# Fox attention: probability-transpose buffer doubled by parity, and the values step delayed by one slot in the schedule

A Trainium2 kernel in raw Bass, reviewed for correctness before it was run.

## The reference

~~~python
import jax, jax.numpy as jnp
from jax import lax
import numpy as np
D_MODEL = 1024
BATCH = 1
SEQ = 1024
DEPTH = 1
FOX_HEAD_DIM = 64
FOX_WIDTH = D_MODEL // 2
FOX_HEADS = FOX_WIDTH // FOX_HEAD_DIM
Q_BLOCK = 128
MLSTM_HEADS = 4
MLSTM_WIDTH = D_MODEL // 2
MLSTM_HEAD_DIM = MLSTM_WIDTH // MLSTM_HEADS
CONV_WIDTH = 4
CHUNK = 128
D_FF = -(-8 * D_MODEL // (3 * 256)) * 256
EPS = 1e-6
IN_SPLIT_SIZES = (
    FOX_WIDTH, FOX_WIDTH, FOX_WIDTH, FOX_HEADS,
    MLSTM_WIDTH, MLSTM_WIDTH, MLSTM_WIDTH, MLSTM_HEADS, MLSTM_HEADS,
    MLSTM_WIDTH,
    D_MODEL, D_MODEL,
)
IN_WIDTH = sum(IN_SPLIT_SIZES)
kernel_name = 'fox_mlstm_gated_hybrid_block'
def rms_norm(x, g):
    xf = x.astype(jnp.float32)
    y = xf * lax.rsqrt(jnp.mean(xf * xf, axis=-1, keepdims=True) + EPS)
    return (y * g.astype(jnp.float32)).astype(x.dtype)
def head_layer_norm(x, g):
    B, S, H, d = x.shape
    xf = x.astype(jnp.float32)
    mu = jnp.mean(xf, axis=-1, keepdims=True)
    xc = xf - mu
    y = xc * lax.rsqrt(jnp.mean(xc * xc, axis=-1, keepdims=True) + EPS)
    return y.reshape(B, S, H * d) * g.astype(jnp.float32)
def causal_conv_silu(u, w, b):
    S = u.shape[1]
    up = jnp.pad(u, ((0, 0), (CONV_WIDTH - 1, 0), (0, 0)))
    y = b + sum(w[j] * up[:, j:j + S] for j in range(CONV_WIDTH))
    return jax.nn.silu(y)
def fox_attention(q, k, v, logf):
    B, S, H, d = q.shape
    nb = S // Q_BLOCK
    scale = d ** -0.5
    c = jnp.cumsum(logf, axis=1).transpose(0, 2, 1)
    q_blocks = q.reshape(B, nb, Q_BLOCK, H, d).transpose(1, 0, 2, 3, 4)
    c_blocks = c.reshape(B, H, nb, Q_BLOCK).transpose(2, 0, 1, 3)
    k_pos = jnp.arange(S)
    def block(args):
        qi, ci, bi = args
        s = jnp.einsum('bqhd,bkhd->bhqk', qi, k).astype(jnp.float32) * scale
        s = s + ci[..., :, None] - c[:, :, None, :]
        q_pos = bi * Q_BLOCK + jnp.arange(Q_BLOCK)
        s = jnp.where(k_pos[None, :] <= q_pos[:, None], s, -jnp.inf)
        p = jax.nn.softmax(s, axis=-1).astype(v.dtype)
        return jnp.einsum('bhqk,bkhd->bqhd', p, v)
    out = lax.map(block, (q_blocks, c_blocks, jnp.arange(nb)))
    return out.transpose(1, 0, 2, 3, 4).reshape(B, S, H, d)
def mlstm_chunkwise(q, k, v, logi, logf):
    B, S, H, d = q.shape
    nc = S // CHUNK
    f32 = jnp.float32
    def to_chunks(t):
        return t.astype(f32).reshape(B, nc, CHUNK, H, -1).transpose(1, 0, 3, 2, 4)
    qc = to_chunks(q)
    kc = to_chunks(k) * (d ** -0.5)
    vc = to_chunks(v)
    ic = to_chunks(logi[..., None])[..., 0]
    fc = to_chunks(logf[..., None])[..., 0]
    causal = jnp.tril(jnp.ones((CHUNK, CHUNK), dtype=bool))
    def step(carry, inp):
        C, n, m = carry
        qi, ki, vi, li, lf = inp
        b = jnp.cumsum(lf, axis=-1)
        a = b + m[..., None]
        D = jnp.where(causal, b[..., :, None] - b[..., None, :] + li[..., None, :], -jnp.inf)
        m_t = jnp.maximum(a, jnp.max(D, axis=-1))
        w_inter = jnp.exp(a - m_t)
        w_intra = jnp.exp(D - m_t[..., None])
        s = jnp.einsum('bhtd,bhsd->bhts', qi, ki) * w_intra
        num = w_inter[..., None] * jnp.einsum('bhvk,bhtk->bhtv', C, qi) + jnp.einsum('bhts,bhsv->bhtv', s, vi)
        den = w_inter * jnp.einsum('bhk,bhtk->bht', n, qi) + jnp.sum(s, axis=-1)
        h = num / jnp.maximum(jnp.abs(den), jnp.exp(-m_t))[..., None]
        m_new = m_t[..., -1]
        w_state = jnp.exp(b[..., -1:] - b + li - m_new[..., None])
        decay = jnp.exp(b[..., -1] + m - m_new)
        C_new = decay[..., None, None] * C + jnp.einsum('bhs,bhsv,bhsk->bhvk', w_state, vi, ki)
        n_new = decay[..., None] * n + jnp.einsum('bhs,bhsk->bhk', w_state, ki)
        return (C_new, n_new, m_new), h
    init = (jnp.zeros((B, H, d, d), f32), jnp.zeros((B, H, d), f32), jnp.zeros((B, H), f32))
    _, h = lax.scan(step, init, (qc, kc, vc, ic, fc))
    return h.transpose(1, 0, 3, 2, 4).reshape(B, S, H, d)
def hybrid_mixer(x, g_mix, w_in, b_fox_f, g_q_fox, g_k_fox, conv_w, conv_b,
                 b_mlstm_i, b_mlstm_f, g_mlstm_h, w_fox_out, w_mlstm_out, w_o):
    B, S, _ = x.shape
    h = rms_norm(x, g_mix)
    proj = h @ w_in
    split_points = [int(p) for p in np.cumsum(IN_SPLIT_SIZES)[:-1]]
    (qa, ka, va, fa, qb, kb, vb, ib, fb, ob, ga, gb) = jnp.split(proj, split_points, axis=-1)
    qa = rms_norm(qa.reshape(B, S, FOX_HEADS, FOX_HEAD_DIM), g_q_fox)
    ka = rms_norm(ka.reshape(B, S, FOX_HEADS, FOX_HEAD_DIM), g_k_fox)
    va = va.reshape(B, S, FOX_HEADS, FOX_HEAD_DIM)
    logf_a = jax.nn.log_sigmoid((fa + b_fox_f).astype(jnp.float32))
    ya = fox_attention(qa, ka, va, logf_a).reshape(B, S, FOX_WIDTH)
    qkb = causal_conv_silu(jnp.concatenate([qb, kb], axis=-1), conv_w, conv_b)
    qb, kb = jnp.split(qkb, 2, axis=-1)
    qb = qb.reshape(B, S, MLSTM_HEADS, MLSTM_HEAD_DIM)
    kb = kb.reshape(B, S, MLSTM_HEADS, MLSTM_HEAD_DIM)
    vb = vb.reshape(B, S, MLSTM_HEADS, MLSTM_HEAD_DIM)
    logi_b = (ib + b_mlstm_i).astype(jnp.float32)
    logf_b = jax.nn.log_sigmoid((fb + b_mlstm_f).astype(jnp.float32))
    hb = mlstm_chunkwise(qb, kb, vb, logi_b, logf_b)
    yb = (head_layer_norm(hb, g_mlstm_h) * jax.nn.sigmoid(ob.astype(jnp.float32))).astype(x.dtype)
    merged = jax.nn.sigmoid(ga) * (ya @ w_fox_out) + jax.nn.sigmoid(gb) * (yb @ w_mlstm_out)
    return merged @ w_o
def swiglu_ffn(x, g_ffn, w_gate, w_up, w_down):
    h = rms_norm(x, g_ffn)
    return (jax.nn.silu(h @ w_gate) * (h @ w_up)) @ w_down
def setup_inputs(seed: int = 0) -> dict:
    key = jax.random.key(seed)
    ks = jax.random.split(key, 20)
    def nrm(k, shape, scale):
        return jax.random.normal(k, shape, jnp.float32) * scale
    return {
        'x': nrm(ks[0], (BATCH, SEQ, D_MODEL), 1.0),
        'g_mix': 1.0 + nrm(ks[1], (DEPTH, D_MODEL), 0.02),
        'w_in': nrm(ks[2], (DEPTH, D_MODEL, IN_WIDTH), D_MODEL ** -0.5),
        'b_fox_f': jnp.linspace(1.0, 4.0, FOX_HEADS)[None, :] + nrm(ks[3], (DEPTH, FOX_HEADS), 0.01),
        'g_q_fox': 1.0 + nrm(ks[4], (DEPTH, FOX_HEAD_DIM), 0.02),
        'g_k_fox': 1.0 + nrm(ks[5], (DEPTH, FOX_HEAD_DIM), 0.02),
        'conv_w': nrm(ks[6], (DEPTH, CONV_WIDTH, 2 * MLSTM_WIDTH), CONV_WIDTH ** -0.5),
        'conv_b': nrm(ks[7], (DEPTH, 2 * MLSTM_WIDTH), 0.01),
        'b_mlstm_i': nrm(ks[8], (DEPTH, MLSTM_HEADS), 0.1),
        'b_mlstm_f': jnp.linspace(3.0, 6.0, MLSTM_HEADS)[None, :] + nrm(ks[9], (DEPTH, MLSTM_HEADS), 0.01),
        'g_mlstm_h': 1.0 + nrm(ks[10], (DEPTH, MLSTM_WIDTH), 0.02),
        'w_fox_out': nrm(ks[11], (DEPTH, FOX_WIDTH, D_MODEL), FOX_WIDTH ** -0.5),
        'w_mlstm_out': nrm(ks[12], (DEPTH, MLSTM_WIDTH, D_MODEL), MLSTM_WIDTH ** -0.5),
        'w_o': nrm(ks[13], (DEPTH, D_MODEL, D_MODEL), D_MODEL ** -0.5),
        'g_ffn': 1.0 + nrm(ks[14], (DEPTH, D_MODEL), 0.02),
        'w_gate': nrm(ks[15], (DEPTH, D_MODEL, D_FF), D_MODEL ** -0.5),
        'w_up': nrm(ks[16], (DEPTH, D_MODEL, D_FF), D_MODEL ** -0.5),
        'w_down': nrm(ks[17], (DEPTH, D_FF, D_MODEL), D_FF ** -0.5),
    }
def reference(x, g_mix, w_in, b_fox_f, g_q_fox, g_k_fox, conv_w, conv_b, b_mlstm_i, b_mlstm_f,
              g_mlstm_h, w_fox_out, w_mlstm_out, w_o, g_ffn, w_gate, w_up, w_down):
    for l in range(DEPTH):
        x = x + hybrid_mixer(x, g_mix[l], w_in[l], b_fox_f[l], g_q_fox[l], g_k_fox[l], conv_w[l], conv_b[l],
                             b_mlstm_i[l], b_mlstm_f[l], g_mlstm_h[l], w_fox_out[l], w_mlstm_out[l], w_o[l])
        x = x + swiglu_ffn(x, g_ffn[l], w_gate[l], w_up[l], w_down[l])
    return x
_drawn_inputs = setup_inputs
def setup_inputs(seed=0):
    import zlib
    import numpy as np
    out = dict(_drawn_inputs(seed))
    spreads = {}
    factors = {'g_mix': 3.843,
     'g_q_fox': 8.0,
     'g_k_fox': 8.0,
     'conv_b': 64.0,
     'b_mlstm_i': 64.0,
     'g_mlstm_h': 8.0,
     'g_ffn': 4.064}
    for name, (base, spread) in spreads.items():
        noise = np.random.default_rng([zlib.crc32(name.encode()), seed]).standard_normal(out[name].shape)
        drawn = base * np.exp(spread * noise) if base else spread * noise
        out[name] = __import__('jax').numpy.asarray(drawn.astype(out[name].dtype))
    for name, factor in factors.items():
        out[name] = (out[name] * factor).astype(out[name].dtype)
    return out
~~~

## The kernel before

This version passed the check below.

Parts that the change does not touch are left out, as marked.

~~~python
from contextlib import ExitStack
import numpy as np
import concourse.bass as bass
from concourse import mybir
F32 = mybir.dt.float32
F32R = mybir.dt.float32r
BF16 = mybir.dt.bfloat16
ACT = mybir.ActivationFunctionType
ALU = mybir.AluOpType
AX_X = mybir.AxisListType.X
P = 128
SEQ = 1024
D_MODEL = 1024
KT = D_MODEL // P
TT = SEQ // P
HALF = SEQ // 2
FOX_HEADS, FOX_DIM = 8, 64
FOX_WIDTH = FOX_HEADS * FOX_DIM
PAIRS = FOX_HEADS // 2
ML_HEADS, ML_DIM = 4, 128
ML_WIDTH = ML_HEADS * ML_DIM
CHUNK = 128
CHUNKS = SEQ // CHUNK
TAPS = 4
D_FF = 2816
FT = D_FF // P
EPS = 1e-6
MASKED = -1e30
LOWEST = -3e38
COL = {}
_at = 0
for _name, _width in (("qa", FOX_WIDTH), ("ka", FOX_WIDTH), ("va", FOX_WIDTH), ("fa", FOX_HEADS),
                      ("qb", ML_WIDTH), ("kb", ML_WIDTH), ("vb", ML_WIDTH), ("ib", ML_HEADS), ("fb", ML_HEADS),
                      ("ob", ML_WIDTH), ("ga", D_MODEL), ("gb", D_MODEL)):
    COL[_name] = _at
    _at += _width
IN_WIDTH = _at
ROW_FA, ROW_IB, ROW_FB = 0, 32, 64
GATE_ROWS = ROW_FB + ML_HEADS
RING = 3
U_GATES = 0
U_VALUES = 1
U_FOX = U_VALUES + 8
FOX_UNITS = 6
U_ML = U_FOX + PAIRS * FOX_UNITS
ML_UNITS = 3
ML_STEPS = CHUNKS // 2
U_MERGE = U_ML + ML_STEPS * ML_UNITS
U_FFN = U_MERGE + 2 * KT
U_END = U_FFN + 3 * FT
assert U_FOX % RING == 0 and FOX_UNITS % RING == 0 and ML_UNITS % RING == 0 and U_MERGE % RING == 0
G_IN_FOX = PAIRS
N_TAPS_COLS = TAPS + 1
N_CONST = 13
def raw_count(n, rounds):
    return n // RING + (1 if n % RING else 0) + rounds
def ml_stores(q, j):
    before = 4 + 2 * PAIRS
    return before + 2 * q + (j == 2) if j % 2 == 0 else before + q
TURN_GAP, VALUES_GAP = 3, 6
ATTEND_AFTER = 20
def fox_schedule():
    def half(j, h):
        return ([("unit", j)] if h == 0 else []) + [("dense", j, h, a, a + 1) for a in range(24)] + [("half", j, h)]
    def then(j, h, x, xh):
        steps = half(j, h)
        return steps[:7] + [("norm", x, xh)] + steps[7:] + [("parts", x, xh)]
    head = half(0, 0) + then(0, 1, 0, 0) + then(1, 0, 0, 1) + then(1, 1, 1, 0) + then(2, 0, 1, 1)
    rest = half(2, 1) + [e for j in (3, 4, 5) for h in (0, 1) for e in half(j, h)]
    steps = 2 * TT
    attend, gap = [[("scores", 0), ("exp", 0), ("scores", 1), ("exp", 1)]], [0]
    for s in range(steps):
        group = [("turn", s, 0)]
        if s + 2 < steps:
            group.append(("scores", s + 2))
        if s // 2 >= 4:
            if s + 2 >= steps:
                attend.append(group)
                gap.append(TURN_GAP)
                group = []
            group.append(("turn", s, 1))
        if s + 2 < steps:
            group.append(("exp", s + 2))
        attend += [group, [("values", s)]]
        gap += [TURN_GAP, VALUES_GAP if s // 2 >= 4 else TURN_GAP + 1]
    n_mm = sum(e[0] == "dense" for e in rest)
    out, seen, used, later = [], 0, 0, []
    for e in rest:
        if e[0] == "dense":
            while used < len(attend) and sum(gap[:used + 1]) * (n_mm - ATTEND_AFTER) <= (seen - ATTEND_AFTER) * sum(gap):
                out += attend[used]
                used += 1
            while later and seen >= later[0][0]:
                out.append(later.pop(0)[1])
            seen += 1
        out.append(e)
        if e[0] == "half" and e[1] in (2, 3) and e[2] == 1:
            later += [(seen + 5 * n, ("conv", e[1], n)) for n in range(TAPS)] + [(seen + 21, ("silu", e[1]))]
    assert not later
    return head + out + [x for a in attend[used:] for x in a]
def ml_schedule():
    steps = [("kq", 0), ("num", 0), ("state", 0), ("kq", 1), ("out", 0), ("num", 1), ("flip", 0), ("state", 1),
             ("out", 1), ("flip", 1)]
    at = [0, 18, 34, 54, 58, 74, 84, 90, 104, 138]
    out, seen = [], 0
    for j in range(ML_UNITS):
        for h in (0, 1):
            if h == 0:
                out.append(("unit", j))
            for a in range(24):
                while at and at[0] <= seen:
                    out.append(steps.pop(0))
                    at.pop(0)
                out.append(("dense", j, h, a, a + 1))
                seen += 1
            out.append(("half", j, h))
    return out + steps
def turn_fill(s, part):
    i = s // 2
    return (s if i < 4 else 8 + 2 * (s - 8)) + part
FILLS = turn_fill(2 * TT - 1, 1) + 1
ML_STEP_COUNT = {"kq": 5, "num": 7, "state": 4, "out": 7, "flip": 1}
ML_SETUP = 3
ML_OFFSET = {}
ML_V_STEPS = 0
# ... lines 126 to 129 left out
Y_BANKS = (4, 5, 7, 6, 2, 3, 4, 5)
X_START = 16
DOWN_START = 16
def ml_at(q, kind, c, steps):
    return ML_SETUP + ML_V_STEPS * q + ML_OFFSET[kind, c] + steps
def hybrid_block(nc, x, g_mix, w_in, b_fox_f, g_q_fox, g_k_fox, conv_w, conv_b, b_mlstm_i, b_mlstm_f,
                 g_mlstm_h, w_fox_out, w_mlstm_out, w_o, g_ffn, w_gate, w_up, w_down, out):
# ... lines 137 to 139 left out
    d_qk = nc.dram_tensor("d_qk", (2 * ML_HEADS, P, SEQ), F32, kind="Internal").ap()
    d_v = nc.dram_tensor("d_v", (TT, P, ML_WIDTH), F32, kind="Internal").ap()
    d_ob = nc.dram_tensor("d_ob", (ML_HEADS, P, SEQ), F32, kind="Internal").ap()
    d_g = nc.dram_tensor("d_g", (2 * KT, P, SEQ), F32, kind="Internal").ap()
    d_c = nc.dram_tensor("d_c", (4, FOX_HEADS, SEQ), F32R, kind="Internal").ap()
    d_m = nc.dram_tensor("d_m", (2, ML_HEADS, SEQ), F32, kind="Internal").ap()
# ... lines 146 to 149 left out
    with ExitStack() as ctx:
        def sb(name, shape, dt=F32, where=ctx):
            return where.enter_context(nc.sbuf_tensor(name, shape, dt))
        def sem(name):
            return ctx.enter_context(nc.semaphore(name))
# ... lines 155 to 177 left out
        def chunk_buffers(n, where):
            return (sb(f"qc{n}", [P, ML_HEADS, CHUNK], where=where), sb(f"kc{n}", [P, ML_HEADS, CHUNK], where=where),
                    sb(f"vc{n}", [P, ML_HEADS, ML_DIM + 1], where=where),
                    sb(f"m_rows{n}", [P, 2, ML_HEADS, CHUNK], where=where),
                    sb(f"oc{n}", [P, ML_HEADS, CHUNK], where=where))
        with ExitStack() as early:
            X0 = sb("X0", [P, TT, D_MODEL], where=early)
            scale0 = sb("scale0", [P, TT, P], where=early)
            dump0 = sb("dump0", [P, 4, D_MODEL], where=early)
        with ExitStack() as gates:
            V = sb("V", [P, TT, FOX_WIDTH], where=gates)
# ... lines 189 to 195 left out
            shift = sb("shift", [GATE_ROWS, SEQ], where=gates)
            wi_em = sb("wi_em", [GATE_ROWS, 2, SEQ], where=gates)
            m_prev = sb("m_prev", [GATE_ROWS, CHUNKS], where=gates)
        with ExitStack() as mid:
            sb("fox_V", [P, TT, FOX_WIDTH], where=mid)
            QHL = sb("QHL", [P, 2, SEQ], F32R, where=mid)
            KHH = sb("KHH", [P, 2, SEQ], F32R, where=mid)
            Y = sb("Y", [P, TT, FOX_WIDTH], where=mid)
            QHC = sb("QHC", [P, 2, SEQ], F32R, where=mid)
            KLC = sb("KLC", [P, 2, SEQ], F32R, where=mid)
        with ExitStack() as mlo:
            sb("ml_before_", [P, 6, 2 * SEQ], where=mlo)
            YB = sb("YB", [P, ML_HEADS, SEQ], where=mlo)
        with ExitStack() as mlp:
            chunk1 = chunk_buffers(1, mlp)
            state = sb("state", [P, ML_HEADS, ML_DIM + 1], where=mlp)
            HN = sb("HN", [P, ML_WIDTH], where=mlp)
        with ExitStack() as late:
            X = sb("X", [P, TT, D_MODEL], where=late)
            scale = sb("scale", [P, TT, P], where=late)
            dump = sb("dump", [P, 4, D_MODEL], where=late)
        big = ctx.enter_context(nc.sbuf_tensor("big_region", [P, 2 * TT * D_MODEL], F32))
        with ExitStack() as fox:
            stage = sb("stage", [P, 2, SEQ], where=fox)
            sq = sb("sq", [P, HALF], where=fox)
            root = sb("root", [P, HALF], where=fox)
            prob = sb("prob", [P, 2, SEQ], where=fox)
            probT = sb("probT", [P, TT, P], where=fox)
            qk_raw = sb("qk_raw", [P, 2, SEQ], where=fox)
            conv_in = sb("conv_in", [P, TAPS - 1 + SEQ], where=fox)
            conv_acc = sb("conv_acc", [P, SEQ], where=fox)
        with ExitStack() as gates2:
            sb("gates_before_", [P, 3, SEQ], where=gates2)
            c_parts = sb("c_parts", [FOX_HEADS, 4, SEQ], F32R, where=gates2)
        with ExitStack() as mlt:
            sb("ml_stage_", [P, 2, SEQ], where=mlt)
            decay = sb("decay", [P, ML_HEADS, CHUNK], where=mlt)
            qs = sb("qs", [P, ML_HEADS, CHUNK], where=mlt)
            sw = sb("sw", [P, ML_HEADS, CHUNK], where=mlt)
            kw = sb("kw", [P, ML_HEADS, ML_DIM], where=mlt)
            hb = sb("hb", [P, ML_HEADS, ML_DIM], where=mlt)
            hsq = sb("hsq", [P, ML_HEADS, ML_DIM], where=mlt)
            sb("ml_probT_", [P, TT, P], where=mlt)
            chunk0 = chunk_buffers(0, mlt)
        with ExitStack() as fin:
            A_hi = sb("A_hi", [P, 3, SEQ], F32R, where=fin)
            A_lo = sb("A_lo", [P, 3, SEQ], F32R, where=fin)
            sg = sb("sg", [P, 2, SEQ], where=fin)
        qc, kc, vc, m_rows, oc = zip(chunk0, chunk1)
        PS = ctx.enter_context(nc.psum_tensor("PS", [P, 8, HALF], F32))
        def score_row(s):
            bank = 2 + 2 * (s % 2)
            return PS[:, bank:bank + 2, :].rearrange("p b n -> p (b n)")[:, 0:(s // 2 + 1) * P]
        x_in = [sem(f"x_in{t}") for t in range(TT)]
        gains_in = sem("gains_in")
        const_in = sem("const_in")
        table_in = sem("table_in")
        const_set = sem("const_set")
        cols_set = sem("cols_set")
        gate_zero = sem("gate_zero")
        gate_raw = sem("gate_raw")
        w_raw = [sem(f"w_raw{s}") for s in range(RING)]
        w_first = sem("w_first")
# ... lines 259 to 290 left out
        probT_set = [sem("probT_set0"), sem("probT_set1")]
        y_mm = sem("y_mm")
        rinv_set = sem("rinv_set")
        y_set = sem("y_set")
        conv_step = sem("conv_step")
        tanh_set = sem("tanh_set")
# ... lines 297 to 329 left out
        def _(pe):
# ... lines 331 to 398 left out
            with pe.Fori(0, PAIRS) as p:
                for step in fox_steps:
# ... lines 401 to 411 left out
                    elif kind == "norm":
# ... lines 413 to 415 left out
                        pe.matmul(PS[:, 2 + 2 * q_or_k + h, :], head_mean[:], sq[:], start=True,
                                  stop=True).then_inc(mean_mm, 1)
                    elif kind == "scores":
                        s, = at
                        i, hd = divmod(s, 2)
# ... lines 421 to 426 left out
                        if s >= 2:
                            pe.wait_ge(prob_set, 2 * TT * p + s - 1)
                        rows = slice(0, (FOX_DIM + 4, P)[hd])
                        passes = ((QHL[:, hd, i * P:(i + 1) * P], KHH[:, hd, :]),
                                  (QHC[rows, hd, i * P:(i + 1) * P], KLC[rows, hd, :]))
# ... lines 432 to 436 left out
                            for first, (query, key) in zip((True, False), passes):
                                last = pe.matmul(dst, query, key[:, part:part + n], start=first,
                                                 stop=not (first or diagonal))
                            if diagonal:
                                last = pe.matmul(PS[:, bank + part // HALF, n - P:n], ident_bf[:], mask_bf[:],
                                                 start=False, stop=True)
                        last.then_inc(score_mm, 1)
                    elif kind == "turn":
                        s, part = at
                        if part == 0:
                            pe.wait_ge(prob_set, 2 * TT * p + s + 1)
                        if part:
                            pe.wait_ge(probT_set[0], 2 * TT * p + s + 1)
                        elif s > 8:
                            pe.wait_ge(probT_set[1], TT * p + s - 8)
                        elif s:
                            pe.wait_ge(probT_set[0], 2 * TT * p + s)
                        for b in range(4 * part, min(4 * part + 4, s // 2 + 1)):
                            last = pe.transpose(PS[:, 6, (b % 4) * P:(b % 4 + 1) * P],
                                                prob[:, s % 2, b * P:(b + 1) * P], ident[:])
                        last.then_inc(prob_turn, 1)
                    elif kind == "values":
                        s, = at
                        i, hd = divmod(s, 2)
                        pe.wait_ge(probT_set[0], 2 * TT * p + s + 1)
                        if i >= 4:
                            pe.wait_ge(probT_set[1], TT * p + s - 7)
                        if s:
                            pe.wait_ge(y_set, 2 * TT * p + s)
                        for b in range(i + 1):
                            head = bass.ds(p * P + hd * FOX_DIM, FOX_DIM)
                            last = pe.matmul(PS[:, 7, 0:FOX_DIM], probT[:, b, :], V[:, b, head],
                                             start=b == 0, stop=b == i)
                        last.then_inc(y_mm, 1)
            pe.wait_ge(ml_v, ML_SETUP)
            with pe.Fori(0, ML_STEPS) as q:
                for step in ml_steps:
                    kind, *at = step
                    if kind == "unit":
                        j, = at
                        pe.wait_ge(w_lo, U_ML + ML_UNITS * q + j + 1)
                    elif kind == "dense":
                        j, h, a, b = at
                        done = 2 * FOX_UNITS * PAIRS + 2 * ML_UNITS * q + 2 * j + h
                        if a == 0:
                            pe.wait_ge(tile_out, done + 1)
                        last = dense(h, j % RING, h, a, b)
                        if b == 24:
                            last.then_inc(tile_mm, 1)
                    elif kind == "kq":
                        c, = at
                        if c == 0:
                            pe.wait_ge(ml_v, ML_SETUP + ML_V_STEPS * q)
                        for which in (0, 1):
                            pe.wait_ge(chunk_in[which][c], 16 * (q + 1))
                        for h in range(ML_HEADS):
                            pe.transpose(PS[:, 6, h * P:(h + 1) * P], kc[c][:, h, :], ident[:])
                        for h in range(ML_HEADS):
                            last = pe.matmul(PS[:, 2, h * P:(h + 1) * P], kc[c][:, h, :], qc[c][:, h, :],
                                             start=True, stop=True)
                        last.then_inc(kq_mm, 1)
                    elif kind == "num":
                        c, = at
# ... lines 500 to 575 left out
            pe.sem_inc(down_mm, DOWN_START)
            with pe.Fori(0, 2) as r:
                for i in range(3):
                    n = U_MERGE + 2 * i + 1
# ... lines 580 to 613 left out
            for h in range(2):
                dense(2 + h, (U_FFN + 1) % RING, h, 0, 24).then_inc(gu_mm, 1)
            with pe.Fori(0, FT // 2 - 1) as r:
                for i in range(2):
                    n = U_FFN + 3 * i + 2
# ... lines 619 to 626 left out
        def _(act):
# ... lines 628 to 691 left out
            with act.Fori(0, PAIRS) as p:
                for step in fox_steps:
# ... lines 694 to 698 left out
                    elif kind == "half":
# ... lines 700 to 708 left out
                        elif j < 4:
# ... lines 710 to 712 left out
                            act.activation(conv_in[:, TAPS - 1 + h * HALF:TAPS - 1 + (h + 1) * HALF],
                                           PS[:, h, :], ACT.Copy).then_inc(tile_out, 1)
                        else:
                            if h == 0:
                                act.wait_ge(stored[j % 2], 16 * (4 + 2 * p + 1))
                            act.wait_ge(tile_mm, n + 3)
                            act.activation(stage[:, j % 2, tokens], PS[:, h, :], ACT.Tanh,
                                           scale=0.5).then_inc(tile_out, 1)
                    elif kind == "norm":
                        x_, h = at
                        if x_ or h:
                            act.wait_ge(qk_norm, 4 * p + 2 * x_ + h)
                        act.wait_ge(mean_mm, 4 * p + 2 * x_ + h + 1)
                        act.activation(root[:], PS[:, 2 + 2 * x_ + h, :], ACT.Sqrt,
                                       bias=eps_col[:]).then_inc(root_set, 1)
                    elif kind == "parts":
                        x_, h = at
                        tokens = slice(h * HALF, (h + 1) * HALF)
                        act.wait_ge(qk_norm, 4 * p + 2 * x_ + h + 1)
                        upper, lower = slice(0, FOX_DIM), slice(FOX_DIM, P)
                        for dst, to, frm in ((QHL, upper, upper), (QHL, lower, lower), (QHC, upper, upper),
                                             (QHC, lower, lower)) if x_ == 0 else \
                                            ((KHH, upper, upper), (KHH, lower, lower), (KHH, lower, upper),
                                             (KHH, upper, lower)):
                            act.activation(dst[to, int(frm is lower), tokens], qk_raw[frm, x_, tokens],
                                           ACT.Copy).then_inc(qk_hi, 1)
                    elif kind == "silu":
                        j, = at
                        act.wait_ge(stored[j % 2], 16 * (4 + 2 * p))
                        act.wait_ge(conv_step, 4 * (2 * p + j - 2) + 4)
                        act.activation(stage[:, j % 2, :], conv_acc[:], ACT.Tanh, scale=0.5).then_inc(tanh_set, 1)
                    elif kind == "turn" and at[1] == 0:
                        s = at[0]
                        n = min(4, s // 2 + 1)
                        if s:
                            act.wait_ge(y_mm, 2 * TT * p + s)
                        act.wait_ge(prob_turn, FILLS * p + turn_fill(s, 0) + 1)
                        act.activation(probT[:, 0:n, :].rearrange("p b q -> p (b q)"), PS[:, 6, 0:n * P],
                                       ACT.Copy).then_inc(probT_set[0], 1)
                    elif kind == "exp":
                        s, = at
                        length = (s // 2 + 1) * P
                        if s >= 2:
                            act.wait_ge(prob_turn, FILLS * p + turn_fill(s - 2, int((s - 2) // 2 >= 4)) + 1)
                            act.wait_ge(rinv_set, 2 * TT * p + s - 1)
                        act.wait_ge(nmax_set, 2 * TT * p + s + 1)
                        act.activation(prob[:, s % 2, 0:length], score_row(s), ACT.Exp, bias=nmax[:, s % 2:s % 2 + 1],
                                       accum_out=psumrow[:, s % 2:s % 2 + 1]).then_inc(prob_set, 1)
            with act.Fori(0, ML_STEPS) as q:
                for step in ml_steps:
                    kind, *at = step
                    if kind == "unit":
                        j, = at
                        act.wait_ge(tile_mm, 2 + 2 * FOX_UNITS * PAIRS + 2 * ML_UNITS * q + 2 * j)
                        split(U_ML + j + 2, ML_UNITS // RING * q)
                    elif kind == "half":
                        j, h = at
                        n = 2 * FOX_UNITS * PAIRS + 2 * ML_UNITS * q + 2 * j + h
                        if h == 0:
                            act.wait_ge(stored[j % 2], 16 * ml_stores(q, j))
                        act.wait_ge(tile_mm, n + 3)
                        act.activation(stage[:, j % 2, h * HALF:(h + 1) * HALF], PS[:, h, :], ACT.Tanh,
                                       scale=0.5).then_inc(tile_out, 1)
                    elif kind == "kq":
                        c, = at
                        act.wait_ge(ml_v, ml_at(q, "kq", c, 2))
                        act.activation(decay[:], decay[:], ACT.Exp).then_inc(decay_set, 1)
                    elif kind == "out":
                        c, = at
# ... lines 782 to 784 left out
            for b in range(2):
                for h in range(2):
                    for i in range(4):
                        n = 4 * h + i
                        if b == 0:
                            act.wait_ge(turned, 2 * KT + n + 1)
                            src = PS[:, Y_BANKS[n], :]
                        else:
                            src = YB[:, i, h * HALF:(h + 1) * HALF]
                        act.activation(actT_hi[:, 4 * b + i, h * HALF:(h + 1) * HALF], src,
# ... lines 795 to 806 left out
            merge_hi(0, 0, 1)
            with act.Fori(0, 2) as r:
                for i in range(3):
                    m = 3 * r + i + 1
# ... lines 811 to 845 left out
            def ffn_tile(m, n, rounds, a_slot):
# ... lines 847 to 854 left out
                for h in range(2):
                    glu_hi(m, h, a_slot)
            with act.Fori(0, FT // 2 - 1) as r:
                for i in range(2):
                    at = 3 * i + 2
# ... lines 860 to 863 left out
        def _(dve):
# ... lines 865 to 887 left out
            for hd in range(2):
                at = slice(hd * FOX_DIM, (hd + 1) * FOX_DIM)
                dve.memset(head_mean[at, at], 1.0 / FOX_DIM).then_inc(cols_set, 1)
            dve.wait_ge(const_set, 8)
            scale_diagonals(0, 0, scale0)
# ... lines 893 to 895 left out
            dve.wait_ge(const_in, 16 * N_CONST)
            dve.tensor_scalar(g_qk[:, 0:1], g_qk[:, 0:1], FOX_DIM ** -0.5, None, ALU.mult).then_inc(cols_set, 1)
            dve.tensor_scalar(g_ml[:], g_ml[:], 0.5, None, ALU.mult).then_inc(cols_set, 1)
            ml = slice(ROW_FB, ROW_FB + ML_HEADS)
# ... lines 900 to 947 left out
            for i, rows_of in enumerate((QHC, KLC)):
                whole = rows_of[:].bitcast(F32)
                dve.memset(whole[FOX_DIM:FOX_DIM + 4, 0, :], 1.0).then_inc(ones_set, 1)
                dve.memset(whole[0:FOX_DIM, 1, :], 0.0).then_inc(ones_set, 1)
                dve.wait_ge(ones_set, 3 * i + 2)
                dve.memset(whole[0:4, 1, :], 1.0).then_inc(ones_set, 1)
            with dve.Fori(0, PAIRS) as p:
                for step in fox_steps:
# ... lines 956 to 959 left out
                    elif kind == "half":
# ... lines 961 to 965 left out
                        if j == 4:
                            dve.tensor_scalar(stage[:, j % 2, :], stage[:, j % 2, :], 1.0, g_ml[:, bass.ds(p, 1)],
                                              ALU.add, ALU.mult).then_inc(tile_set, 1)
                        else:
                            dve.tensor_scalar(stage[:, j % 2, :], stage[:, j % 2, :], 0.5, 0.5, ALU.mult,
                                              ALU.add).then_inc(tile_set, 1)
                    elif kind == "conv":
# ... lines 973 to 975 left out
                        if n == 0:
                            dve.wait_ge(tile_out, 2 * FOX_UNITS * p + 2 * j + 4)
                            dve.tensor_scalar(conv_acc[:], conv_in[:, tap:tap + SEQ], taps[:, tile, tap].opt(),
                                              taps[:, tile, TAPS].opt(), ALU.mult, ALU.add).then_inc(conv_step, 1)
                        else:
                            dve.wait_ge(conv_step, 4 * (2 * p + j - 2) + n)
                            dve.scalar_tensor_tensor(conv_acc[:], conv_in[:, tap:tap + SEQ],
# ... lines 983 to 991 left out
                                                 root[:], ALU.mult, ALU.mult).then_inc(qk_norm, 1)
                    elif kind == "parts":
                        x_, h = at
                        tokens = slice(h * HALF, (h + 1) * HALF)
                        for hd in range(2):
                            rows = slice(hd * FOX_DIM, (hd + 1) * FOX_DIM)
                            other = slice((1 - hd) * FOX_DIM, (2 - hd) * FOX_DIM)
                            hi = (QHL, KHH)[x_][rows, hd, tokens].bitcast(F32)
                            dst = KLC[rows, hd, tokens] if x_ else QHL[other, hd, tokens]
                            dve.wait_ge(qk_hi, 16 * p + 8 * x_ + 4 * h + hd + 1)
                            dve.tensor_tensor(dst, qk_raw[rows, x_, tokens], hi,
                                              ALU.subtract).then_inc(qk_set, 1)
                    elif kind == "silu":
                        j, = at
                        n = 2 * p + j - 2
                        dve.wait_ge(tanh_set, n + 1)
                        dve.scalar_tensor_tensor(stage[:, j % 2, :], stage[:, j % 2, :], 1.0, conv_acc[:], ALU.add,
                                                 ALU.mult).then_inc(conv_mul, 1)
                        dve.wait_ge(conv_mul, n + 1)
                        dve.tensor_scalar(stage[:, j % 2, :], stage[:, j % 2, :],
                                          0.5 if j == 2 else 0.5 * ML_DIM ** -0.5, None,
                                          ALU.mult).then_inc(tile_set, 1)
                    elif kind == "scores":
                        s, = at
                        dve.wait_ge(score_mm, 2 * TT * p + s + 2)
                        dve.tensor_reduce(nmax[:, s % 2:s % 2 + 1], score_row(s), AX_X, ALU.max,
                                          negate=True).then_inc(nmax_set, 1)
                    elif kind == "turn":
                        s, part = at
                        n = s // 2 + 1 - 4
                        if part == 0:
                            dve.wait_ge(prob_set, 2 * TT * p + s + 1)
                            dve.reciprocal(rinv[:, s % 2:s % 2 + 1],
                                           psumrow[:, s % 2:s % 2 + 1]).then_inc(rinv_set, 1)
                        else:
                            dve.wait_ge(y_mm, 2 * TT * p + s)
                            dve.wait_ge(prob_turn, FILLS * p + turn_fill(s, 1) + 1)
                            dve.tensor_copy(probT[:, 4:4 + n, :].rearrange("p b q -> p (b q)"),
                                            PS[:, 6, 0:n * P]).then_inc(probT_set[1], 1)
                    elif kind == "values":
                        s, = at
                        i, hd = divmod(s, 2)
                        n = 2 * TT * p + s
                        dve.wait_ge(rinv_set, n + 1)
                        dve.wait_ge(y_mm, n + 1)
                        dve.tensor_scalar(Y[:, i, bass.ds(p * P + hd * FOX_DIM, FOX_DIM)], PS[:, 7, 0:FOX_DIM],
                                          rinv[:, hd:hd + 1], None, ALU.mult).then_inc(y_set, 1)
            for c in range(2):
                dve.memset(vc[c][:, :, ML_DIM:ML_DIM + 1], 1.0).then_inc(ml_v, 1)
            dve.memset(state[:].rearrange("p h n -> p (h n)"), 0.0).then_inc(ml_v, 1)
            with dve.Fori(0, ML_STEPS) as q:
                for step in ml_steps:
                    kind, *at = step
                    if kind == "unit":
                        j, = at
                        split(U_ML + j + 2, ML_UNITS // RING * q)
                        continue
                    if kind == "half":
                        j, h = at
                        if h:
                            dve.wait_ge(tile_out, 2 * FOX_UNITS * PAIRS + 2 * ML_UNITS * q + 2 * j + h + 3)
                            dve.tensor_scalar(stage[:, j % 2, :], stage[:, j % 2, :], 0.5, 0.5, ALU.mult,
                                              ALU.add).then_inc(tile_set, 1)
                        continue
                    if kind == "dense":
                        continue
                    c, = at
                    chunk = bass.ds(2 * q + c, 1)
                    def step_done(n, kind=kind, c=c):
# ... lines 1061 to 1131 left out
            def piece_lo(b, h, i):
                n = 4 * h + i
                tokens = slice(h * HALF, (h + 1) * HALF)
                src = YB[:, i, tokens] if b else PS[:, Y_BANKS[n], :]
                dve.wait_ge(act_hi, 2 * KT + 8 * b + n + 1)
                dve.tensor_tensor(actT_lo[:, 4 * b + i, tokens], src, actT_hi[:, 4 * b + i, tokens].bitcast(F32),
# ... lines 1138 to 1187 left out
            for t in range(TT):
                dve.wait_ge(x_in[t], 32)
            with dve.Fori(0, 2) as r:
                for i in range(3):
                    merge_tile(3 * r + i + 1, U_MERGE + 2 * i + 1, 2 * r, (i + 1) % 3)
# ... lines 1193 to 1218 left out
            def ffn_tile(m, n, rounds, a_slot):
# ... lines 1220 to 1230 left out
                a_lo_part(KT + m, 1, a_slot, 1)
            with dve.Fori(0, FT // 2 - 1) as r:
                for i in range(2):
                    at = 3 * i + 2
# ... lines 1235 to 1239 left out
        def _(sp):
# ... lines 1241 to 1252 left out
            for b, name in enumerate(("va", "vb")):
                for u in range(4):
# ... lines 1255 to 1258 left out
                    sp.dma_start(W_raw[:, n % RING, :].rearrange("p (k n) -> p k n", k=2),
                                 src.rearrange("(k p) n -> p k n", p=P)).then_inc(w_raw[n % RING], 16)
            with sp.Fori(0, PAIRS) as p:
                for j, name in enumerate(("qa", "ka", "qb", "kb", "ob", "ga")):
                    load(U_FOX + FOX_UNITS * p + j, j % RING, w_cols(w_in, P * p + COL[name]))
            with sp.Fori(0, ML_STEPS) as q:
                for j in range(ML_UNITS):
                    col = COL["ga"] + P * G_IN_FOX + P * ML_UNITS * q + P * j
# ... lines 1267 to 1282 left out
            for t in range(TT):
                sp.dma_start(X[:, t, :], x_tiles[t]).then_inc(x_in[t], 16)
            with sp.Fori(0, 2) as r:
                for i in range(3):
                    n = U_MERGE + 6 * r + 2 * i + 3
# ... lines 1288 to 1291 left out
            load(U_FFN + 1, (U_FFN + 1) % RING, w_cols(w_up, 0))
            with sp.Fori(0, FT // 2 - 1) as r:
                for i in range(2):
                    n = U_FFN + 6 * r + 3 * i + 2
# ... lines 1296 to 1310 left out
        def _(pool):
# ... lines 1312 to 1332 left out
            consts = (
                [(gate_bias[row:row + n, :], b[0].rearrange("(p a) -> p a", a=1))
                 for row, b, n in ((ROW_FA, b_fox_f, FOX_HEADS), (ROW_IB, b_mlstm_i, ML_HEADS),
                                   (ROW_FB, b_mlstm_f, ML_HEADS))]
                + [(g_qk[hd * FOX_DIM:(hd + 1) * FOX_DIM, i:i + 1], g[0].rearrange("(p a) -> p a", a=1))
                   for i, g in enumerate((g_q_fox, g_k_fox)) for hd in range(2)]
                + [(g_ml[:], g_mlstm_h[0].rearrange("(k p) -> p k", p=P))]
# ... lines 1340 to 1366 left out
            def load_c(p):
                wait(score_mm, 2 * TT * p + 1)
                for hd, q_row in enumerate((FOX_DIM, 0)):
                    for i, rows_of in enumerate((QHC, KLC)):
                        rows = slice(q_row + 2 * i, q_row + 2 * i + 2)
                        pool.dma_start(rows_of[rows, hd:hd + 1, :],
                                       d_c[2 * i:2 * i + 2, bass.ds(2 * p + hd, 1), :]).then_inc(c_in[i], 16)
            def store_tile(p, n):
                wait(tile_set, 4 * p + n + 1)
                store(one((d_qk, d_qk, d_ob, d_g)[n], p + ML_HEADS if n == 1 else p), n % 2)
            def load_chunk(n, c):
                tok = bass.ds(CHUNK * n, CHUNK)
# ... lines 1379 to 1387 left out
            def load_o(n, c):
                pool.dma_start(oc[c][:], d_ob[:, :, bass.ds(CHUNK * n, CHUNK)].rearrange("h p t -> p h t"))\
                    .then_inc(chunk_in[5][c], 16)
            with pool.Fori(0, PAIRS - 1) as p:
                load_c(p)
                for n in range(4):
# ... lines 1394 to 1427 left out
            def load_g(m):
                for i in range(2):
                    pool.dma_start(sg[:, i, :], one(d_g, m + KT * i)).then_inc(g_in[i], 16)
            with pool.Fori(0, ML_STEPS - 1) as q:
                ml_stage(q, True)
            ml_stage(ML_STEPS - 1, False)
            pool.wait_ge(stored[0], 16 * ml_stores(ML_STEPS, 0))
            pool.wait_ge(stored[1], 16 * ml_stores(ML_STEPS, 1))
            with pool.Fori(1, KT) as m:
                wait(a_lo, 2 * m)
                load_g(m)
            split(U_FFN)
            split(U_FFN + 1)
_INS = ["x", "g_mix", "w_in", "b_fox_f", "g_q_fox", "g_k_fox", "conv_w", "conv_b", "b_mlstm_i", "b_mlstm_f",
        "g_mlstm_h", "w_fox_out", "w_mlstm_out", "w_o", "g_ffn", "w_gate", "w_up", "w_down"]
def kernel(**inputs):
# ... lines 1444 to 1447 left out
    for name in _INS:
        a = np.ascontiguousarray(inputs[name])
        arrays[f"in_{name}"] = a
        args.append(nc.dram_tensor(f"in_{name}", a.shape, F32, kind="ExternalInput").ap())
    out = nc.dram_tensor("out", (1, SEQ, D_MODEL), F32, kind="ExternalOutput").ap()
# ... lines 1453 to 1456 left out
~~~

## The change

The attention loop gets a second transposed-probability buffer, so that one row block can be transposed and drained while the previous block's product with V is still outstanding. `fox_schedule` now issues `values(s-1)` after the transposes of step `s`, which gives ScalarE and VectorE time to evacuate bank 6 before TensorE needs the result. The second buffer takes no new space, because it lies over `sq` and `root`, which only the norm steps at the head of each pair use. The waits on `y_mm` are relaxed by one step, and a `y_set` wait protects `rinv` under the new order.

~~~diff
--- before.py
+++ after.py
@@ -56,9 +56,9 @@
     return n // RING + (1 if n % RING else 0) + rounds
 def ml_stores(q, j):
     before = 4 + 2 * PAIRS
     return before + 2 * q + (j == 2) if j % 2 == 0 else before + q
-TURN_GAP, VALUES_GAP = 3, 6
+TURN_GAP, VALUES_GAP = 3, 4
 ATTEND_AFTER = 20
 def fox_schedule():
     def half(j, h):
         return ([("unit", j)] if h == 0 else []) + [("dense", j, h, a, a + 1) for a in range(24)] + [("half", j, h)]
@@ -68,22 +68,16 @@
     head = half(0, 0) + then(0, 1, 0, 0) + then(1, 0, 0, 1) + then(1, 1, 1, 0) + then(2, 0, 1, 1)
     rest = half(2, 1) + [e for j in (3, 4, 5) for h in (0, 1) for e in half(j, h)]
     steps = 2 * TT
     attend, gap = [[("scores", 0), ("exp", 0), ("scores", 1), ("exp", 1)]], [0]
-    for s in range(steps):
-        group = [("turn", s, 0)]
-        if s + 2 < steps:
-            group.append(("scores", s + 2))
-        if s // 2 >= 4:
-            if s + 2 >= steps:
-                attend.append(group)
-                gap.append(TURN_GAP)
-                group = []
-            group.append(("turn", s, 1))
-        if s + 2 < steps:
-            group.append(("exp", s + 2))
-        attend += [group, [("values", s)]]
-        gap += [TURN_GAP, VALUES_GAP if s // 2 >= 4 else TURN_GAP + 1]
+    for s in range(steps + 1):
+        if s < steps:
+            attend.append([("turn", s, 0)] + ([("scores", s + 2)] if s + 2 < steps else []))
+            gap.append(TURN_GAP)
+        group = ([("turn", s, 1)] if 4 <= s // 2 < TT else []) + ([("exp", s + 2)] if s + 2 < steps else []) \
+            + ([("values", s - 1)] if s else [])
+        attend.append(group)
+        gap.append(VALUES_GAP if s // 2 >= 4 else TURN_GAP)
     n_mm = sum(e[0] == "dense" for e in rest)
     out, seen, used, later = [], 0, 0, []
     for e in rest:
         if e[0] == "dense":
@@ -223,8 +217,12 @@
             probT = sb("probT", [P, TT, P], where=fox)
             qk_raw = sb("qk_raw", [P, 2, SEQ], where=fox)
             conv_in = sb("conv_in", [P, TAPS - 1 + SEQ], where=fox)
             conv_acc = sb("conv_acc", [P, SEQ], where=fox)
+        with ExitStack() as fox2:
+            sb("fox_before_", [P, 2, SEQ], where=fox2)
+            probT_odd = sb("probT_odd", [P, TT, P], where=fox2)
+        probT = (probT, probT_odd)
         with ExitStack() as gates2:
             sb("gates_before_", [P, 3, SEQ], where=gates2)
             c_parts = sb("c_parts", [FOX_HEADS, 4, SEQ], F32R, where=gates2)
         with ExitStack() as mlt:
@@ -464,9 +462,9 @@
                         if s:
                             pe.wait_ge(y_set, 2 * TT * p + s)
                         for b in range(i + 1):
                             head = bass.ds(p * P + hd * FOX_DIM, FOX_DIM)
-                            last = pe.matmul(PS[:, 7, 0:FOX_DIM], probT[:, b, :], V[:, b, head],
+                            last = pe.matmul(PS[:, 7, 0:FOX_DIM], probT[s % 2][:, b, :], V[:, b, head],
                                              start=b == 0, stop=b == i)
                         last.then_inc(y_mm, 1)
             pe.wait_ge(ml_v, ML_SETUP)
             with pe.Fori(0, ML_STEPS) as q:
@@ -743,12 +741,12 @@
                         act.activation(stage[:, j % 2, :], conv_acc[:], ACT.Tanh, scale=0.5).then_inc(tanh_set, 1)
                     elif kind == "turn" and at[1] == 0:
                         s = at[0]
                         n = min(4, s // 2 + 1)
-                        if s:
-                            act.wait_ge(y_mm, 2 * TT * p + s)
+                        if s >= 2:
+                            act.wait_ge(y_mm, 2 * TT * p + s - 1)
                         act.wait_ge(prob_turn, FILLS * p + turn_fill(s, 0) + 1)
-                        act.activation(probT[:, 0:n, :].rearrange("p b q -> p (b q)"), PS[:, 6, 0:n * P],
+                        act.activation(probT[s % 2][:, 0:n, :].rearrange("p b q -> p (b q)"), PS[:, 6, 0:n * P],
                                        ACT.Copy).then_inc(probT_set[0], 1)
                     elif kind == "exp":
                         s, = at
                         length = (s // 2 + 1) * P
@@ -1019,15 +1017,17 @@
                     elif kind == "turn":
                         s, part = at
                         n = s // 2 + 1 - 4
                         if part == 0:
+                            if s >= 2:
+                                dve.wait_ge(y_set, 2 * TT * p + s - 1)
                             dve.wait_ge(prob_set, 2 * TT * p + s + 1)
                             dve.reciprocal(rinv[:, s % 2:s % 2 + 1],
                                            psumrow[:, s % 2:s % 2 + 1]).then_inc(rinv_set, 1)
                         else:
-                            dve.wait_ge(y_mm, 2 * TT * p + s)
+                            dve.wait_ge(y_mm, 2 * TT * p + s - 1)
                             dve.wait_ge(prob_turn, FILLS * p + turn_fill(s, 1) + 1)
-                            dve.tensor_copy(probT[:, 4:4 + n, :].rearrange("p b q -> p (b q)"),
+                            dve.tensor_copy(probT[s % 2][:, 4:4 + n, :].rearrange("p b q -> p (b q)"),
                                             PS[:, 6, 0:n * P]).then_inc(probT_set[1], 1)
                     elif kind == "values":
                         s, = at
                         i, hd = divmod(s, 2)
~~~

## The check

The check is the build for the chip, then a run in the instruction-level simulator with its race detector on. The run must end, and the outputs must be finite and agree with the reference within bounds. The ways it can end:

A. it passes
B. a data race: two accesses to the same memory (SBUF, PSUM or DRAM) that nothing orders, a PSUM bank conflict among them
C. a semaphore race: a wait that different increments can meet, or an increment or clear that is not ordered with a wait and can change what the wait sees
D. deadlock or hang: instructions wait on each other for ever, whether the build finds the cycle, the simulator stops, or the run times out
E. NaN or inf turns up in an output or on the way
F. wrong values: finite, but they differ from the reference by more than the check allows
G. a read of memory that was never written or still holds another tile's data, or an access out of bounds
H. the build refuses the kernel: no space, an operand or instruction that the hardware rules do not allow, or a check of the builder such as low-precision accumulation
I. the chip stops the program with an error

## The review, before the run

**Aliasing of `probT_odd` (highest risk).** `fox_before_` covers `stage` (2048 floats). `probT_odd` therefore covers `sq` (blocks 0–3) and `root` (blocks 4–7), 1024 floats exactly, and ends where `prob` begins.

- Within a trip, all four norms are in `head`, before the first attention group.
  - ScalarE's first write there, `turn(1,0)`, follows its own `act.wait_ge(mean_mm, 4 * p + 2 * x_ + h + 1)`, so TensorE has read `sq`.
  - VectorE first writes the `root` half at `turn(9,1)`. Its `qk_hi` waits in `parts(1,1)` come from ScalarE, which had waited for `qk_norm`. The last read of `root` is therefore over.
- Across trips, `values(15)` is the last attention step and TensorE runs in order.
  - `tile_mm` for the next trip's first half therefore implies that the read of `probT_odd` has ended.
  - The `sq` writer is not shown. ScalarE would be covered by that `tile_mm` wait, and VectorE by its `y_mm` wait in `values(15)`.
  - ScalarE writes `root` only after `mean_mm`, which is later still on TensorE.
- In the mLSTM phase, `decay` and `qs` lie over the same bytes. The shown ScalarE access to `decay` waits on `ml_v`. VectorE gets there only after `dve.wait_ge(y_mm, n + 1)` with n at its last value.

**`probT[s % 2]` reuse.** `values(s-2)` is the previous reader. ScalarE waits `y_mm >= 16p + s - 1`, which is the completion of `values(0..s-2)`. VectorE's part 1 waits for the same value. For s = 0 and 1 ScalarE has no `y_mm` wait, but its `prob_turn` wait names a transpose that TensorE issues after the previous trip's `values(15)`.

**Bank 6.** The fill order is unchanged, so `turn_fill` holds: 8 + 16 = 24 = `FILLS`. Part 1 waits `probT_set[0] >= 16p + s + 1`. Part 0 for s > 8 waits `probT_set[1] >= 8p + s - 8`, the drain of s-1. At s = 8 it waits for eight ScalarE drains. At s = 0 the earlier `values(15)` already waited for the last VectorE drain.

**Bank 7.** `values(s)` waits `y_set >= 16p + s`, and consecutive values steps keep their order. The trip boundary is as before.

**`rinv` and `psumrow`.** `turn(s,0)` now precedes `values(s-1)` on VectorE, but they use different columns. The column being overwritten was last read by `values(s-2)`. The old transitive cover now reaches only `values(s-3)`, and the new `dve.wait_ge(y_set, 2 * TT * p + s - 1)` restores it. For s = 0 and 1, the `qk_hi` chain in the head has already observed VectorE work later than the previous trip. `exp(s+2)` still waits for `rinv_set` of s before it replaces `psumrow`.

**`prob`, scores, `nmax`.** `exp(s+2)` still follows the final transpose of s and waits for its fill. `scores(s+2)` still waits for `prob_set` of s. Neither relation changed.

**Deadlock.** The engines walk one list.
- The list runs `turn(s,0)`, `scores(s+2)`, `turn(s,1)`, `exp(s+2)`, `values(s-1)`.
- TensorE's `turn(s,1)` needs ScalarE's `turn(s,0)`, which needs `values(s-2)` from the previous group.
- `values(s-1)` needs drains of s-1 and `y_set` of s-2, both earlier.
- VectorE's `turn(s+1,0)` needs its own `values(s-1)`, also earlier.
- No shown attention wait points forward.

**Schedule arithmetic.** `attend` has 1 + 16 + 17 = 34 groups, and `gap` has 34 entries summing to 48 + 24 + 36 = 108. With 168 dense matmuls the last group, `values(15)`, falls after the dense work and is appended. The `s // 2 < TT` bound keeps out `turn(16,1)`. Each step appears once, so increments per trip stay 16, 8, 16 and 24 for `probT_set[0]`, `probT_set[1]`, `y_mm` and `prob_turn`.

**Initialised reads and numerics.** `values(s)` reads blocks 0..i. Part 0 writes min(4, i+1) of them and part 1 writes 4..i, into the same parity buffer. All three shown uses of `probT` are indexed. The arithmetic is unchanged.

**Least trust.** The `sq`/`root` overlay across the pair boundary deserves the least, with the GpSimd loads of `chunk1` over `V` next. The waits for those loads are not shown, but the final `y_mm` and `y_set` counts they could use are unchanged.

Chances: A 89%, B 5%, C 1%, D 2%, E 0.5%, F 1%, G 0.5%, H 1%, I 0%.

Forecast: A

## The result

The version passed the check.

## An earlier try

An earlier version of this change failed with a data race:

~~~text
RaceCondition: Single-core race (core 0)
WRITE(rinv) without proper synchronization with prior op READ(rinv) which is DVE instruction #97, but this WRITE is only synchronized with DVE instructions through #93.
Prior Instruction I-4539 : DVE TensorScalarPtr out=[dt.float32@Y_set:R[DVE_tmp_4537][[4096, 128], [1, 64]]] in=[dt.float32@PS_set+3584:[[4096, 128], [1, 64]], dt.float32@rinv_set:[[2, 128], [1, 1]]] op0=AluOpType.mult reverse0=False op1=AluOpType.bypass reverse1=False apply_transpose=False is_tensor_scalar_addr=False is_scalar_tensor_tensor=False is_tensor_tensor_scan=False negate_second_output=False  update:S[y_set]++1
Current Instruction I-4541 : DVE Reciprocal wait:S[prob_set]>=R[DVE_tmp_4471] out=[dt.float32@rinv_set:[[2, 128], [1, 1]]] in=[dt.float32@psumrow_set:[[2, 128], [1, 1]]]  update:S[rinv_set]++1
~~~

From that version to this one:

~~~diff
--- before.py
+++ after.py
@@ -51,19 +51,19 @@
 assert U_FOX % RING == 0 and FOX_UNITS % RING == 0 and ML_UNITS % RING == 0 and U_MERGE % RING == 0
 G_IN_FOX = PAIRS
 N_TAPS_COLS = TAPS + 1
 N_CONST = 13
 def raw_count(n, rounds):
     return n // RING + (1 if n % RING else 0) + rounds
 def ml_stores(q, j):
     before = 4 + 2 * PAIRS
     return before + 2 * q + (j == 2) if j % 2 == 0 else before + q
-TURN_GAP, VALUES_GAP = 3, 6
+TURN_GAP, VALUES_GAP = 3, 4
 ATTEND_AFTER = 20
 def fox_schedule():
     def half(j, h):
         return ([("unit", j)] if h == 0 else []) + [("dense", j, h, a, a + 1) for a in range(24)] + [("half", j, h)]
     def then(j, h, x, xh):
         steps = half(j, h)
         return steps[:7] + [("norm", x, xh)] + steps[7:] + [("parts", x, xh)]
     head = half(0, 0) + then(0, 1, 0, 0) + then(1, 0, 0, 1) + then(1, 1, 1, 0) + then(2, 0, 1, 1)
     rest = half(2, 1) + [e for j in (3, 4, 5) for h in (0, 1) for e in half(j, h)]
@@ -1012,18 +1012,20 @@
                     elif kind == "scores":
                         s, = at
                         dve.wait_ge(score_mm, 2 * TT * p + s + 2)
                         dve.tensor_reduce(nmax[:, s % 2:s % 2 + 1], score_row(s), AX_X, ALU.max,
                                           negate=True).then_inc(nmax_set, 1)
                     elif kind == "turn":
                         s, part = at
                         n = s // 2 + 1 - 4
                         if part == 0:
+                            if s >= 2:
+                                dve.wait_ge(y_set, 2 * TT * p + s - 1)
                             dve.wait_ge(prob_set, 2 * TT * p + s + 1)
                             dve.reciprocal(rinv[:, s % 2:s % 2 + 1],
                                            psumrow[:, s % 2:s % 2 + 1]).then_inc(rinv_set, 1)
                         else:
                             dve.wait_ge(y_mm, 2 * TT * p + s - 1)
                             dve.wait_ge(prob_turn, FILLS * p + turn_fill(s, 1) + 1)
                             dve.tensor_copy(probT[s % 2][:, 4:4 + n, :].rearrange("p b q -> p (b q)"),
                                             PS[:, 6, 0:n * P]).then_inc(probT_set[1], 1)
                     elif kind == "values":
~~~

## Which parts matter

Each of these was run through the same check:

- the change without its part at lines 60 to 60 (from `TURN_GAP, VALUES_GAP = 3, 6`) of the kernel before: passed the check

## Why

**The `rinv` column.** This place decided the outcome, and the earlier try shows it. That try lacked the `y_set` wait. It stopped with "WRITE(rinv) without proper synchronization with prior op READ(rinv)", the reader being a `TensorScalarPtr` that multiplies by `rinv` and the writer a `Reciprocal`.

In the old list VectorE ran `values(s-1)` before `turn(s,0)`. Its wait on `y_mm` there reached TensorE's `values(s-1)`, which had itself waited `y_set >= 16p + s - 1`. That proved VectorE's `values(s-2)`, the last reader of the column, complete.

In the new list `turn(s,0)` comes before `values(s-1)`, so the last such wait VectorE has made is in `values(s-2)`. It proves `values(s-3)` only. The wait on `prob_set` adds too little: `exp(s)` waits for the `tensor_reduce` of step s, which VectorE issues before `values(s-2)`.

The added line closes this:

`dve.wait_ge(y_set, 2 * TT * p + s - 1)`

Within a trip, `values(0)` to `values(s-2)` make s - 1 increments, so the count names exactly the last reader. One less would leave that reader uncovered. One more would make `turn(s,0)` wait for `values(s-1)`, which stands later in VectorE's own stream, and VectorE would stop (neither was run).

The step from the earlier try to this version also changed `VALUES_GAP` from 6 to 4. The change with 6 kept passed, so the spacing is not what removed the race. The wait is.

**The two `probT` buffers.** `values(s)` reads `probT[s % 2]`, and both drains write the buffer of the same parity. The previous reader of that buffer is `values(s-2)`. ScalarE waits `y_mm, 2 * TT * p + s - 1` for it, and VectorE's part 1 waits for the same count.

Had ScalarE kept the old count, the program should hang from s = 8 on (not run). In TensorE's order `turn(s,1)` stands before `values(s-1)`. `turn(s,1)` waits on `probT_set[0]` from ScalarE's `turn(s,0)`, and that would wait for `values(s-1)`.

**The overlay.** `fox_before_` takes 2048 floats per partition, the size of `stage`. `probT_odd` then takes 1024, which is `sq` plus `root`, 512 each, and ends where `prob` begins. Part 0 writes at most four blocks, which is the `sq` half. ScalarE has already waited on `mean_mm` for the matmuls that read `sq`. VectorE writes the `root` half only after the `qk_hi` waits of `parts`, which follow `qk_norm`. All norms stand in `head`, before the first attention group.

**Bank 6, `psumrow` and the counts.** The fill order is unchanged, and each trip still makes 24 fills. `exp(s+2)` still waits on `rinv_set` before it replaces `psumrow`. Each step still appears once, so the increments per trip are as before. The bound `4 <= s // 2 < TT` keeps out a `turn(16, 1)` when the loop is extended by one.

**What the evidence does not settle.** No run isolates the overlay or the relaxed `y_mm` counts, so their safety rests on the pass and on the lines shown. The writer of `sq` and the `chunk1` loads are in omitted parts, covered only by the pass. No run shows whether the new order is faster.

## On a chip

The pass says nothing of time on a chip, and nothing shown settles whether the reordering helps there. The Trainium skill's page "PSUM — Partial Sum Buffer" says that two engines on one bank and quadrant at once raise an error. For bank 6 the code rests on `prob_turn`, `probT_set[0]` and `probT_set[1]`, and no chip run is shown.

## The review in hindsight

The review was right, and the step that decided it was: "The old transitive cover now reaches only `values(s-3)`, and the new `dve.wait_ge(y_set, 2 * TT * p + s - 1)` restores it." It compared the last reader of the column with what VectorE had really observed. The earlier try failed on just that pair of accesses.

Its count of the groups, 34 with gaps summing to 108, and its check of the order of steps on each engine also hold.

The ranking gave the least trust to the `sq`/`root` overlay, for which the writer of `sq` is not shown. The only failure shown came from an earlier version without the wait, at `rinv`, a small column whose protection had been a side effect of the old order. The review did close that place, so the forecast did not suffer.

## What to carry to other kernels

When a consumer step is moved later in a schedule, list every buffer it reads and ask which wait used to prove that read complete. The protection may have been a transitive effect of a wait that now comes too late, as with `rinv`. This holds inside one engine too: the race shown was between two VectorE instructions in program order. Give the wait the exact count of the last reader, and check that this reader does not itself depend on the waiter, as it would if it stood later in the same engine's stream.
